# A change to a kernel

A Trainium2 kernel in raw Bass for eight cores. Each change is traced through the code before it is run; then its result is given, and at the end why.

## The reference

~~~python
import jax, jax.numpy as jnp
from jax import lax
import numpy as np
D_MODEL = 1024
BATCH = 4
SEQ = 8192
DEPTH = 1
ATT_HEADS = 8
ATT_KV_HEADS = 2
ATT_HEAD_DIM = 64
WINDOW = 128
ATT_BLOCK = 128
RET_HEADS = 4
RET_QK_DIM = 64
RET_V_DIM = 128
RET_CHUNK = 128
ROT_BASE = 10000.0
ATT_WIDTH = ATT_HEADS * ATT_HEAD_DIM
ATT_KV_WIDTH = ATT_KV_HEADS * ATT_HEAD_DIM
RET_QK_WIDTH = RET_HEADS * RET_QK_DIM
RET_WIDTH = RET_HEADS * RET_V_DIM
MIX_WIDTH = ATT_WIDTH + RET_WIDTH
IN_SPLITS = (ATT_WIDTH, ATT_KV_WIDTH, ATT_KV_WIDTH, ATT_WIDTH,
             RET_QK_WIDTH, RET_QK_WIDTH, RET_WIDTH, RET_WIDTH)
IN_WIDTH = sum(IN_SPLITS)
RMS_EPS = 1e-6
GN_EPS = 1e-6
NEG_INF = -1e30
kernel_name = "hymba_swa_sink_retention_hybrid"
def rmsnorm(x, g):
    xf = x.astype(jnp.float32)
    y = xf * lax.rsqrt(jnp.mean(xf * xf, axis=-1, keepdims=True) + RMS_EPS)
    return (y * g.astype(jnp.float32)).astype(x.dtype)
def sliding_window_attention(q, k, v, sinks):
    B, S = q.shape[0], q.shape[1]
    N = S // ATT_BLOCK
    G = ATT_HEADS // ATT_KV_HEADS
    q = q.reshape(B, N, ATT_BLOCK, ATT_KV_HEADS, G, ATT_HEAD_DIM)
    k = k.reshape(B, N, ATT_BLOCK, ATT_KV_HEADS, ATT_HEAD_DIM)
    v = v.reshape(B, N, ATT_BLOCK, ATT_KV_HEADS, ATT_HEAD_DIM)
    def with_prev(t):
        prev = jnp.concatenate([jnp.zeros_like(t[:, :1]), t[:, :-1]], axis=1)
        return jnp.concatenate([prev, t], axis=2)
    kk, vv = with_prev(k), with_prev(v)
    scale = ATT_HEAD_DIM ** -0.5
    s = jnp.einsum('bnqhgd,bnkhd->bnhgqk', q, kk).astype(jnp.float32) * scale
    qi = jnp.arange(ATT_BLOCK)[:, None]
    kj = jnp.arange(2 * ATT_BLOCK)[None, :]
    diff = qi + ATT_BLOCK - kj
    band = (diff >= 0) & (diff < WINDOW)
    in_cur = kj >= ATT_BLOCK
    blk = jnp.arange(N)[:, None, None]
    valid = band[None] & ((blk > 0) | in_cur[None])
    s = jnp.where(valid[None, :, None, None], s, NEG_INF)
    sink = jnp.broadcast_to(
        sinks.astype(jnp.float32).reshape(ATT_KV_HEADS, G)[None, None, :, :, None, None],
        s.shape[:-1] + (1,))
    p = jax.nn.softmax(jnp.concatenate([s, sink], axis=-1), axis=-1)[..., :-1]
    o = jnp.einsum('bnhgqk,bnkhd->bnqhgd', p.astype(v.dtype), vv)
    return o.reshape(B, S, ATT_WIDTH)
def rotate_pairs(t, cos, sin):
    B, S, H, D = t.shape
    tf = t.astype(jnp.float32).reshape(B, S, H, D // 2, 2)
    a, b = tf[..., 0], tf[..., 1]
    c, s = cos[None, :, None, :], sin[None, :, None, :]
    out = jnp.stack([a * c - b * s, a * s + b * c], axis=-1)
    return out.reshape(B, S, H, D).astype(t.dtype)
def retention(q, k, v, gn_gain):
    B, S = q.shape[0], q.shape[1]
    C = RET_CHUNK
    N = S // C
    pos = jnp.arange(S, dtype=jnp.float32)
    theta = 1.0 / (ROT_BASE ** jnp.linspace(0.0, 1.0, RET_QK_DIM // 2, dtype=jnp.float32))
    ang = pos[:, None] * theta[None, :]
    cos, sin = jnp.cos(ang), jnp.sin(ang)
    q = rotate_pairs(q, cos, sin)
    k = rotate_pairs(k, cos, sin) * (RET_QK_DIM ** -0.5)
    log_gamma = jnp.log(1.0 - 2.0 ** (-5.0 - jnp.arange(RET_HEADS, dtype=jnp.float32)))
    idx = jnp.arange(C, dtype=jnp.float32)
    rel = idx[:, None] - idx[None, :]
    decay_in = jnp.where(rel >= 0, jnp.exp(log_gamma[:, None, None] * jnp.maximum(rel, 0.0)), 0.0)
    k_dec = jnp.exp(log_gamma[:, None] * (C - 1 - idx)[None, :])
    q_dec = jnp.exp(log_gamma[:, None] * (idx + 1)[None, :])
    chunk_decay = jnp.exp(log_gamma * C)
    q = q.reshape(B, N, C, RET_HEADS, RET_QK_DIM)
    k = k.reshape(B, N, C, RET_HEADS, RET_QK_DIM)
    v = v.reshape(B, N, C, RET_HEADS, RET_V_DIM)
    sc = jnp.einsum('bnchd,bnmhd->bnhcm', q, k) * decay_in[None, None]
    o_inner = jnp.einsum('bnhcm,bnmhe->bnche', sc, v)
    kv_chunk = jnp.einsum('bnmhd,bnmhe,hm->bnhde', k, v, k_dec).astype(jnp.float32)
    def step(state, kv):
        return state * chunk_decay[None, :, None, None] + kv, state
    init = jnp.zeros((B, RET_HEADS, RET_QK_DIM, RET_V_DIM), jnp.float32)
    _, prev = lax.scan(step, init, jnp.moveaxis(kv_chunk, 1, 0))
    prev = jnp.moveaxis(prev, 0, 1)
    o_cross = jnp.einsum('bnchd,bnhde,hc->bnche', q, prev, q_dec)
    o = (o_inner + o_cross).astype(jnp.float32).reshape(B, S, RET_HEADS, RET_V_DIM)
    mu = jnp.mean(o, axis=-1, keepdims=True)
    var = jnp.mean(jnp.square(o - mu), axis=-1, keepdims=True)
    o = (o - mu) * lax.rsqrt(var + GN_EPS)
    o = o.reshape(B, S, RET_WIDTH) * gn_gain.astype(jnp.float32)
    return o.astype(v.dtype)
def setup_inputs(seed: int = 0) -> dict:
    key = jax.random.key(seed)
    ks = jax.random.split(key, 8)
    x = jax.random.normal(ks[0], (BATCH, SEQ, D_MODEL), jnp.float32)
    norm_g = 1.0 + 0.02 * jax.random.normal(ks[1], (DEPTH, D_MODEL), jnp.float32)
    w_in = jax.random.normal(ks[2], (DEPTH, D_MODEL, IN_WIDTH), jnp.float32) * D_MODEL ** -0.5
    att_sinks = 0.5 * jax.random.normal(ks[3], (DEPTH, ATT_HEADS), jnp.float32)
    ret_gn_g = 1.0 + 0.02 * jax.random.normal(ks[4], (DEPTH, RET_WIDTH), jnp.float32)
    w_out = jax.random.normal(ks[5], (DEPTH, MIX_WIDTH, D_MODEL), jnp.float32) * MIX_WIDTH ** -0.5
    final_g = 1.0 + 0.02 * jax.random.normal(ks[6], (D_MODEL,), jnp.float32)
    return {"x": x, "norm_g": norm_g, "w_in": w_in, "att_sinks": att_sinks,
            "ret_gn_g": ret_gn_g, "w_out": w_out, "final_g": final_g}
def reference(x, norm_g, w_in, att_sinks, ret_gn_g, w_out, final_g):
    B, S = x.shape[0], x.shape[1]
    cuts = np.cumsum(IN_SPLITS)[:-1].tolist()
    for l in range(DEPTH):
        h = rmsnorm(x, norm_g[l])
        proj = jnp.einsum('bsd,de->bse', h, w_in[l])
        aq, ak, av, az, rq, rk, rv, rz = jnp.split(proj, cuts, axis=-1)
        a = sliding_window_attention(
            aq.reshape(B, S, ATT_HEADS, ATT_HEAD_DIM),
            ak.reshape(B, S, ATT_KV_HEADS, ATT_HEAD_DIM),
            av.reshape(B, S, ATT_KV_HEADS, ATT_HEAD_DIM),
            att_sinks[l]) * jax.nn.silu(az)
        r = retention(
            rq.reshape(B, S, RET_HEADS, RET_QK_DIM),
            rk.reshape(B, S, RET_HEADS, RET_QK_DIM),
            rv.reshape(B, S, RET_HEADS, RET_V_DIM),
            ret_gn_g[l]) * jax.nn.silu(rz)
        mix = jnp.concatenate([a, r], axis=-1)
        x = x + jnp.einsum('bse,ed->bsd', mix, w_out[l])
    return rmsnorm(x, final_g)
~~~

## The kernel

This version passes the check below. Parts that the changes do not touch are left out, as marked.

~~~python
import math
from contextlib import ExitStack
import numpy as np
import ml_dtypes
import concourse.bass as bass
import concourse.mybir as mybir
from concourse.bass_utils import run_bass_kernel_spmd
F32 = mybir.dt.float32
BF16 = mybir.dt.bfloat16
AF = mybir.ActivationFunctionType
ALU = mybir.AluOpType
AX = mybir.AxisListType
D = 1024
NCORES = 8
SEQ = 8192
HALF = SEQ // 2
CH = 128
RMS_EPS = 1e-6
# ... lines 19 to 26 stand in the diff
NX = 7
NTB = 5
# ... lines 29 to 43 stand in the diff
       "pv", "orr", "kv", "o0", "o1", "mt"]
)
class Passed:
    def __init__(self, e):
        self.e = e
        self.level = {}
    def wait_ge(self, sem, n):
        if n > self.level.get(sem.name, 0):
            self.e.wait_ge(sem, n)
            self.level[sem.name] = n
def build_program(NP, NM):
# ... lines 55 to 59 left out
    x_d = dram("x_all", [NT * CH, D], F32)
    cs_d = dram("cs_pre", [128, NP * 64], F32)
# ... lines 62 to 67 left out
    fg_d = dram("fg_rep", [128, D], F32)
    gn_d = dram("gn_col", [128, 4], F32)
    snk_d = dram("sinks_rep", [128, 8], F32)
    msk_d = dram("masks", [128, 512], BF16)
    cz_d = dram("causal01", [128, 512], F32)
    cd_d = dram("cdtab", [128, 256], F32)
    idb_d = dram("ident_bf", [128, 128], BF16)
    out_d = dram("out", [NM * CH, D], F32, kind="ExternalOutput")
    def sb(name, shape, dt):
        return es.enter_context(nc.sbuf_tensor(name, list(shape), dt))
    def slots(name, n, shape, dt):
        return [sb(f"{name}{i}", shape, dt) for i in range(n)]
    Wa = sb("Wa", [128, 8, WA], BF16)
    Wb = sb("Wb", [128, 8, WB], BF16)
# ... lines 82 to 84 left out
    fg_rep = sb("fg_rep_s", [128, D], F32)
    gn_col = sb("gn_col_s", [128, 8], F32)
    sinks = sb("sinks_s", [128, 8], F32)
    negsinkmax = sb("negsinkmax", [128, 1], F32)
    masks = sb("masks_s", [128, 512], BF16)
    causal = sb("causal_s", [128, 512], F32)
    cdtab = sb("cdtab_s", [128, 256], F32)
    ident_bf = sb("ident_bf_s", [128, 128], BF16)
    neghalf = sb("neghalf", [128, 8], F32)
    cst = sb("cst", [128, 8], F32)
    sinkmax = sb("sinkmax", [128, 1], F32)
    ones_bf = sb("ones_bf", [128, 128], BF16)
    sinks2 = sb("sinks2", [128, 8], F32)
    wstage = slots("wstage", NST, [128, WP], F32)
    xs = slots("xs", NX, [128, DE], F32)
    tb_all = sb("tb", [128, NTB * 512], F32)
    tb = [tb_all[:, i * 512:(i + 1) * 512] for i in range(NTB)]
    junk = sb("junk", [128, DE], BF16)
    stat = slots("stat", 4, [128, 4], F32)
    hm = slots("hh", 2, [128, D], BF16)
    hT = slots("hT", 2, [128, D], BF16)
    aqT = slots("aqT", 2, [128, 512], BF16)
    kTa = [[sb(f"kTa{i}_{g}", [128, 128], BF16) for g in range(2)] for i in range(NKV)]
    Vaug = slots("Vaug", NKV, [128, 2, 65], BF16)
    rotu = sb("rotu0", [128, 512], F32)
    rotw = sb("rotw0", [128, 512], F32)
    qkp_all = sb("qkp", [128, 2 * 1024 + 128], BF16)
    qkp = [qkp_all[:, i * 1024:(i + 1) * 1024] for i in range(2)]
    qkT = slots("qkT", 2, [128, 8, 128], BF16)
    rv = slots("rv", 3, [128, 512], BF16)
# ... lines 115 to 120 stand in the diff
    sqk = sb("sqk0", [128, 128], BF16)
    Mq = slots("Mq", 2, [128, 2], F32)
    Mk = slots("Mk", 3, [128, 2], F32)
    tmpc = slots("tmpc", 2, [128, 8], F32)
    negC = slots("negC", 2, [128, 2], F32)
    osq = sb("osq0", [128, 4, 132], F32)
    esk = slots("esk", 2, [128, 8], F32)
    scD = slots("scD", 2, [128, 512], BF16)
    Sst = sb("Sst", [128, 2, 128], F32)
# ... lines 130 to 132 left out
    gg = sb("gg0", [128, 512], F32)
    mix = slots("mix", 2, [128, D], BF16)
    mixT = slots("mixT", 2, [128, D], BF16)
# ... lines 136 to 138 left out
    NHS = len(ring)
    ring = [ring[(i - NP) % NHS] for i in range(NHS)]
    Gbf, GT = yy[0][:, 0:D].bitcast(BF16), yy[1][:, 0:D].bitcast(BF16)
    def hh(c):
        return ring[c % NHS] if c < NP else hm[(c - NP) % 2]
# ... lines 144 to 146 left out
    def ring_bank(j, k):
        return bank[RING[(2 * j + k) % 4]]
# ... lines 149 to 153 left out
    block = es.enter_context(nc.Block())
    def tbx(c):
        return (4, 0, 1, 2, 3)[(c - NP) % NTB]
    def hte_dve(c):
# ... lines 158 to 163 stand in the diff
        w = Passed(e)
# ... lines 165 to 171 stand in the diff
        def load_w(n):
            st, q, _ = w_piece(n)
            if n >= NST:
                free_stage(n - NST)
# ... lines 176 to 182 stand in the diff
                e.dma_start(out=st[:, 0:D], in_=wo_d[kb * 128:(kb + 1) * 128, :]).then_inc(q, 16)
        def free_stage(n):
# ... lines 185 to 194 stand in the diff
                w.wait_ge(s["wo"], n - 18 + 1)
        def load_tb(c):
            if c < NP + NTB:
                if c > NP:
                    w.wait_ge(s["rotw"], NP // 2 - 4 + c - NP)
# ... lines 200 to 236 stand in the diff
            e.dma_start_transpose(out=hT[c % 2][:].rearrange("p (k t) -> p k t", k=8), in_=hh(c)[:]).then_inc(s[f"th{c % 2}"], 16)
        def qk_transposed(m):
            w.wait_ge(s["qkb"], NP // 2 + m + 1)
            if m >= 2:
# ... lines 241 to 248 left out
        def store(m):
            w.wait_ge(s["fin"], m + 1)
            e.dma_start(out=out_d[m * CH:(m + 1) * CH, :], in_=yy[m % 2][:, 0:D]).then_inc(s[f"st{m % 2}"], 16)
        qk_transposed(0)
        rows_transposed(NP + 2)
        for n in range(20, 26):
            load_w(n)
# ... lines 256 to 275 left out
        e.wait_ge(s["st0"], 16 * n0)
        e.wait_ge(s["st1"], 16 * (NM - 1 - n0))
        e.wait_ge(s["sl0"], 16)
        e.wait_ge(s["sl1"], 16)
    def pe_program(e):
        w = Passed(e)
        def rows_of(c):
            if c < NP + NPE:
                w.wait_ge(s["hTe_d"], n_hte(c, True))
                w.wait_ge(s["hTe_a"], n_hte(c, False))
            else:
                w.wait_ge(s[f"th{c % 2}"], 16 * ((c - NP - NPE) // 2 + 1))
        def by_token(out, W, w0, n, c):
            for kb in range(8):
                last = e.matmul(out, lhsT=hT[c % 2][:, kb * 128:(kb + 1) * 128], rhs=W[:, kb, w0:w0 + n],
                                start=(kb == 0), stop=(kb == 7))
            return last
        def by_feature(out, W, w0, c):
            for kb in range(8):
                last = e.matmul(out, lhsT=W[:, kb, w0:w0 + 128], rhs=hT[c % 2][:, kb * 128:(kb + 1) * 128],
# ... lines 296 to 302 stand in the diff
            if c == 0:
                w.wait_ge(s["ident"], 16)
            pb = bank[c % 2].bitcast(BF16)
            for kb in range(8):
                last = e.transpose(pb[:, kb * 128:(kb + 1) * 128], hh(c)[:, kb * 128:(kb + 1) * 128], ident_bf[:])
            last.then_inc(s["tp"], 1)
        def prefix_keys(c):
            b = bank[RING[2 + (c // 2) % 2]]
            rows_of(c)
            if c == 0:
# ... lines 313 to 319 stand in the diff
                for half in range(2):
                    last = e.matmul(bank[3 + j * 2 + half],
                                    lhsT=qk_pre[(c // 2) % 4][:, (c % 2) * 256 + j * 128:(c % 2) * 256 + (j + 1) * 128],
                                    rhs=hh(c)[:, half * 512:(half + 1) * 512], start=(c == 0), stop=(c == NP - 1))
            last.then_inc(s["g"], 1)
        def key_value(c, b, done):
            by_feature(b[:, 0:128], Wa, A_AK, c)
            by_token(b[:, 128:256], Wa, A_AV, 128, c).then_inc(done, 1)
        for i in range(NP + 1):
            if i >= 5:
                prefix_state(i - 5)
# ... lines 331 to 337 stand in the diff
        transposes(NP + 1)
        def project(j):
# ... lines 340 to 351 stand in the diff
                w.wait_ge(s["rotw"], NP // 2)
                e.matmul(bank[7][:, 0:128], lhsT=ones_bf[:], rhs=sqk[:], start=True, stop=True).then_inc(s["nkp"], 1)
                rows_of(NP + 1)
# ... lines 355 to 368 stand in the diff
            elif j <= 3:
                w.wait_ge(s["Mk"], j + 1)
            else:
                w.wait_ge(s["yy1"], j - 3)
            by_token(ring_bank(j, 3), Wa, A_RV, 512, c).then_inc(s["rvp"], 1)
            w.wait_ge(s["sqq"], j + 1)
            e.matmul(ring_bank(j, 4)[:, 0:512], lhsT=ones_bf[:], rhs=sqq[:], start=True, stop=True).then_inc(s["nq"], 1)
# ... lines 376 to 381 stand in the diff
            by_token(ring_bank(j, 6), Wb, B_AZ, 512, c).then_inc(s["az"], 1)
            w.wait_ge(s["rv"], j + 1)
            by_token(ring_bank(j, 7), Wb, B_RZ, 512, c).then_inc(s["rz"], 1)
        def scores(m):
            x, y = pairs(m)
            w.wait_ge(s["aqT"], m + 1)
            for blk, first in ((0, x), (1, y)):
                slot = (NP + m - 1 + blk) % NKV
                if blk == 0:
                    if m == 0:
                        w.wait_ge(s["gte_d"], 1)
# ... lines 393 to 396 left out
                else:
                    w.wait_ge(s["kT"], 2 * (m + 2))
                    if m == 0:
                        w.wait_ge(s["s0"], 2)
# ... lines 401 to 404 left out
                for g in range(2):
# ... lines 406 to 408 left out
                    last = e.matmul(b, lhsT=kTa[slot][g][:], rhs=aqT[m % 2][:], start=not masked, stop=True)
                last.then_inc(s["sc0"] if blk == 0 else s["sc1"], 1)
        def retention_scores(m):
# ... lines 412 to 414 left out
            for j in range(2):
                for r in range(2):
                    q = r * 2 + j
                    last = e.matmul(b[:, q * 128:(q + 1) * 128], lhsT=qkT[m % 2][:, r * 4 + 2 + j, :],
                                    rhs=qkT[m % 2][:, r * 4 + j, :], start=True, stop=True)
            last.then_inc(s["scT"], 1)
        def values(m):
# ... lines 422 to 424 left out
            for g in range(2):
                for j in range(4):
                    for blk in range(2):
                        last = e.matmul(pair[:, g * 512 + j * 65:g * 512 + (j + 1) * 65],
# ... lines 429 to 431 left out
        def retention_out(m):
# ... lines 433 to 435 left out
            for j in range(2):
                for r in range(2):
# ... lines 438 to 441 left out
                    last = e.matmul(o, lhsT=qkT[m % 2][:, r * 4 + j, :], rhs=Sbf[m % 2][:, j, :], start=False, stop=True)
            last.then_inc(s["orr"], 1)
        def state(m):
            b = bank[pairs(m)[0] + 1]
            for j in range(2):
                for r in range(2):
                    q = r * 2 + j
                    last = e.matmul(b[:, j * 128:(j + 1) * 128],
# ... lines 450 to 452 left out
        def output(m):
# ... lines 454 to 458 left out
            for half in range(2):
# ... lines 460 to 468 left out
                for kb in range(8):
                    last = e.matmul(b, lhsT=mixT[m % 2][:, kb * 128:(kb + 1) * 128],
                                    rhs=Wo[:, kb, half * 512:(half + 1) * 512], start=(kb == 0), stop=(kb == 7))
                last.then_inc(s["o0"] if half == 0 else s["o1"], 1)
        def first_state_transposes():
            for j in range(2):
                w.wait_ge(s["gbf_a"], 2)
                w.wait_ge(s["gbf_d"], 2)
                pb = bank[3 + j].bitcast(BF16)
                for kb in range(8):
                    last = e.transpose(pb[:, kb * 128:(kb + 1) * 128],
                                       Gbf[:, j * 1024 + kb * 128:j * 1024 + (kb + 1) * 128], ident_bf[:])
                last.then_inc(s["gt"], 1)
        def first_state():
            for j in range(2):
                w.wait_ge(s["gte_d"] if j == 0 else s["gte_a"], 1)
                for kb in range(8):
                    last = e.matmul(bank[5][:, j * 256:(j + 1) * 256],
                                    lhsT=GT[:, j * 1024 + kb * 128:j * 1024 + (kb + 1) * 128],
                                    rhs=Wa[:, kb, A_RV:A_RV + 512].rearrange("p (r j e) -> p j r e", r=2, j=2)[:, j],
                                    start=(kb == 0), stop=(kb == 7))
            last.then_inc(s["gf"], 1)
# ... lines 491 to 496 stand in the diff
            if t == 0:
                project(1)
                first_state()
# ... lines 500 to 518 left out
        for kb in range(8):
            last = e.transpose(pb[:, kb * 128:(kb + 1) * 128], mix[m % 2][:, kb * 128:(kb + 1) * 128], ident_bf[:])
        last.then_inc(s["mt"], 1)
        output(NM - 1)
# ... lines 523 to 542 stand in the diff
                w.wait_ge(s[f"th{c % 2}"], 16 * ((c - 2 - NP - NPE) // 2 + 1))
            e.activation(out=hh(c)[:], in_=xs[c % NX][:, 0:D], func=AF.Copy, scale=stat[c % 4][:, 2:3]).then_inc(s["hh_a"], 1)
        def evict_rows(c):
            w.wait_ge(s["tp"], c + 1)
            if c >= 2:
                w.wait_ge(s["kp"], c - 1)
            e.activation(out=hT[c % 2][:], in_=bank[c % 2].bitcast(BF16)[:, 0:1024], func=AF.Copy).then_inc(s["hTe_a"], 1)
        def cast_keys(n):
            st, q, v = w_piece(n)
            w.wait_ge(q, v)
# ... lines 553 to 570 stand in the diff
            if kb < 4:
                e.activation(out=Wo[:, kb, :], in_=st[:, 0:D], func=AF.Copy).then_inc(s["wo"], 1)
            else:
                w.wait_ge(s["gnc"], 1)
                e.activation(out=Wo[:, kb, :], in_=st[:, 0:D], func=AF.Copy, scale=gn_col[:, kb:kb + 1]).then_inc(s["wo"], 1)
        def evict_queries(j):
            b = ring_bank(j, 0)
            w.wait_ge(s["aq"], j + 1)
            e.activation(out=aqT[j % 2][:], in_=b, func=AF.Copy).then_inc(s["aqT"], 1)
            e.activation(out=sqq[:], in_=b, func=AF.Square).then_inc(s["sqq"], 1)
        def evict_values(c, b):
            w.wait_ge(s["kT"], 2 * (c - NP + 2))
            e.activation(out=Vaug[c % NKV][:, :, 0:64], in_=b[:, 128:256].rearrange("p (g d) -> p g d", g=2),
                         func=AF.Copy).then_inc(s["va"], 1)
            e.activation(out=sqk[:], in_=b[:, 0:128], func=AF.Square).then_inc(s["sqk"], 1)
        def evict_rv(j):
            w.wait_ge(s["rvp"], j + 1)
            e.activation(out=rv[j % 3][:], in_=ring_bank(j, 3), func=AF.Copy).then_inc(s["rv"], 1)
        def gates(j):
            for gi in range(2):
                w.wait_ge(s["az"] if gi == 0 else s["rz"], j + 1)
                e.activation(out=gate[j % 2][:, gi * 512:(gi + 1) * 512], in_=ring_bank(j, 6 + gi), func=AF.Tanh,
                             scale=0.5).then_inc(s["tanh"], 1)
        def exponentials(m, blk):
            w.wait_ge(s["sc0"] if blk == 0 else s["sc1"], m + 1)
            w.wait_ge(s["negC"], m + 1)
            e.activation(out=PT[m % 2][blk][:], in_=two(pairs(m)[blk]), func=AF.Exp, bias=negC[m % 2][:, 0:1],
                         scale=ATT_SCALE).then_inc(s["exp0"] if blk == 0 else s["exp1"], 1)
        def sink(m):
            if m == 0:
                w.wait_ge(s["sk1"], 1)
            e.activation(out=esk[m % 2][:], in_=sinks2[:], func=AF.Exp, bias=negC[m % 2][:, 0:1], scale=1.0).then_inc(s["esk"], 1)
# ... lines 603 to 608 left out
        def state(m):
            if m == 0:
                w.wait_ge(s["s0"], 2)
            else:
                w.wait_ge(s["sst"], 2 * m)
            e.activation(out=Sbf[m % 2][:], in_=Sst[:], func=AF.Copy).then_inc(s["sbf"], 1)
        def square_y(m):
            w.wait_ge(s["yy1"], m + 1)
            if m >= 1:
                w.wait_ge(s["sqy"], m)
            w.wait_ge(s["sqx"], min(NT, NP + m + 6) if m < NM - 6 else NT)
            e.activation(out=junk[:, 0:D + 1], in_=yy[m % 2][:, 0:D + 1], func=AF.Square,
# ... lines 621 to 628 stand in the diff
            if not hte_dve(i):
# ... lines 630 to 637 stand in the diff
        rows(NP + NPE)
# ... lines 639 to 644 stand in the diff
            e.activation(out=Gbf[:, 2 * i * 512:(2 * i + 1) * 512], in_=bank[3 + 2 * i], func=AF.Copy).then_inc(s["gbf_a"], 1)
        gates(0)
        cast_out(0)
        evict_queries(1)
        w.wait_ge(s["gt"], 2)
        e.activation(out=GT[:, 1024:2048], in_=bank[4].bitcast(BF16)[:, 0:1024], func=AF.Copy).then_inc(s["gte_a"], 1)
        w.wait_ge(s["akav"], 2)
        evict_values(NP + 1, ring_bank(1, 1))
        for kb in range(1, 4):
            cast_out(kb)
        for t in range(NM):
# ... lines 656 to 669 left out
            if c < NT:
                rows(c)
# ... lines 672 to 681 left out
            elif t == 2:
                w.wait_ge(s["late5"], 16)
                e.activation(out=fg_rep[:], in_=fg_rep[:], func=AF.Copy, scale=math.sqrt(D)).then_inc(s["fgs"], 1)
        for m in range(NM - 3, NM):
            square_y(m)
# ... lines 687 to 697 stand in the diff
                w.wait_ge(s["kp"], c - 1)
            if c == NP + 1:
# ... lines 700 to 706 stand in the diff
            if kb >= 1:
                w.wait_ge(s["wv"], kb)
            e.tensor_reduce(out=vmean[:], in_=v, axis=AX.X, op=ALU.add).then_inc(s["rvsum"], 1)
            w.wait_ge(s["gs"], 1)
            w.wait_ge(s["rvsum"], kb + 1)
            e.tensor_scalar(out=vmean[:], in0=vmean[:], scalar1=col, scalar2=1.0 / 128, op0=ALU.mult,
                            op1=ALU.mult).then_inc(s["rvmean"], 1)
            w.wait_ge(s["rvmean"], kb + 1)
            e.scalar_tensor_tensor(out=Wa[:, kb, 0:512].rearrange("p (h e) -> p h e", h=4), in0=v, scalar=col,
                                   in1=vmean[:].unsqueeze(2).to_broadcast([128, 4, 128]), op0=ALU.mult,
                                   op1=ALU.subtract).then_inc(s["wv"], 1)
        def rotation(n, b, t3, u4, w4, outs, split):
# ... lines 719 to 721 left out
            w.wait_ge(s["qkb"], n)
            e.tensor_tensor(out=u4, in0=src, in1=cC.unsqueeze(2).to_broadcast([128, 8, 2, 32]), op=ALU.mult).then_inc(s["rotu"], 1)
            e.tensor_tensor(out=w4, in0=src, in1=cS.unsqueeze(2).to_broadcast([128, 8, 2, 32]), op=ALU.mult).then_inc(s["rotw"], 1)
            w.wait_ge(s["rotw"], n + 1)
            e.tensor_tensor(out=outs[0], in0=split(u4[:, :, 0, :]), in1=split(w4[:, :, 1, :]), op=ALU.subtract).then_inc(s["qka"], 1)
            e.tensor_tensor(out=outs[1], in0=split(w4[:, :, 0, :]), in1=split(u4[:, :, 1, :]), op=ALU.add).then_inc(s["qkb"], 1)
# ... lines 728 to 743 left out
                e.tensor_copy(out=kTa[c % NKV][g][g * 64:(g + 1) * 64, :], in_=b[g * 64:(g + 1) * 64, 0:128]).then_inc(s["kT"], 1)
# ... lines 745 to 748 left out
            e.tensor_reduce(out=Mq[j % 2][:, 0:1], in_=ring_bank(j, 4)[:, 0:512], axis=AX.X, op=ALU.max).then_inc(s["Mq"], 1)
# ... lines 750 to 825 left out
        def retention_mix(m):
            w.wait_ge(s["gpow"], m + 1)
            w.wait_ge(s["gg"], m + 1)
            e.tensor_tensor(out=mix[m % 2][:, 512:1024].rearrange("p (h e) -> p h e", h=4),
                            in0=gg[:].rearrange("p (h e) -> p h e", h=4),
                            in1=gns[m % 2][:, 8:12].unsqueeze(2).to_broadcast([128, 4, 128]), op=ALU.mult).then_inc(s["mixr"], 1)
        def residual(m):
            for half in range(2):
                w.wait_ge(s["o0"] if half == 0 else s["o1"], m + 1)
                if m >= 2:
                    w.wait_ge(s[f"st{m % 2}"], 16 * (m // 2))
                e.tensor_tensor(out=yy[m % 2][:, half * 512:(half + 1) * 512], in0=ring_bank(m + 3, 8 + half),
                                in1=xs[(NP + m) % NX][:, half * 512:(half + 1) * 512], op=ALU.add).then_inc(
                                    s["yy0"] if half == 0 else s["yy1"], 1)
        def finish(m):
            w.wait_ge(s["ypow"], m + 1)
            if m == 0:
                w.wait_ge(s["fgs"], 1)
            y = yy[m % 2]
            for a, z in ((0, D),) if m < NM - 1 else ((0, 512), (512, D)):
                e.scalar_tensor_tensor(out=y[:, a:z], in0=y[:, a:z], scalar=stat2[m % 2][:, 2:3], in1=fg_rep[:, a:z],
# ... lines 847 to 863 stand in the diff
        w.wait_ge(s["late0"], 16)
        e.tensor_scalar(out=gn_col[:, 4:8], in0=gn_col[:, 0:4], scalar1=0.5 * math.sqrt(128.0), scalar2=None,
                        op0=ALU.mult).then_inc(s["gnc"], 1)
        w.wait_ge(s["late1"], 16)
        e.tensor_scalar(out=sinks2[:], in0=sinks[:], scalar1=math.log(2.0), scalar2=None, op0=ALU.add).then_inc(s["sk1"], 1)
        e.tensor_reduce(out=sinkmax[:], in_=sinks[:], axis=AX.X, op=ALU.max).then_inc(s["sk2"], 1)
        w.wait_ge(s["sk2"], 1)
        e.tensor_scalar(out=negsinkmax[:], in0=sinkmax[:], scalar1=-1.0, scalar2=None, op0=ALU.mult).then_inc(s["sk3"], 1)
# ... lines 872 to 874 left out
        evict_keys(NP, ring_bank(0, 1))
        rotate_main(0)
        for i in range(2):
            w.wait_ge(s["g"], NP)
            e.tensor_copy(out=Gbf[:, (2 * i + 1) * 512:(2 * i + 2) * 512], in_=bank[4 + 2 * i]).then_inc(s["gbf_d"], 1)
# ... lines 880 to 887 left out
        e.tensor_copy(out=GT[:, 0:1024], in_=bank[3].bitcast(BF16)[:, 0:1024]).then_inc(s["gte_d"], 1)
# ... lines 889 to 938 left out
    def pool_program(e):
        w = Passed(e)
        e.memset(neghalf[:], -0.5)
        for x in xs[:-1]:
            e.memset(x[:, D:D + 1], math.sqrt(D * RMS_EPS))
        e.memset(xs[-1][:, D:D + 1], math.sqrt(D * RMS_EPS)).then_inc(s["ebias"], 1)
# ... lines 945 to 948 left out
                e.memset(kTa[i][g][:], 0.0)
            e.memset(Vaug[i][:], 2.0)
        for y in yy:
# ... lines 952 to 976 stand in the diff
            w.wait_ge(s["exp0"] if blk == 0 else s["exp1"], m + 1)
            sgn, op = (1, ALU.is_gt) if blk == 0 else (-1, ALU.is_ge)
            p = PT[m % 2][blk][:]
            e.affine_select(out=p, in_=p, pattern=[[0, 8], [-sgn, 128]], compare_op=op, fill=0.0, base=0,
                            channel_multiplier=sgn).then_inc(s["sel"], 1)
        def group_scale(m):
# ... lines 983 to 986 left out
            e.tensor_tensor(out=G[:, 8:12], in0=G[:, 0:4], in1=neghalf[:, 0:4], op=ALU.pow).then_inc(s["gpow"], 1)
        def out_scale(m):
            w.wait_ge(s["sqy"], m + 1)
            if m >= 2:
# ... lines 991 to 1008 stand in the diff
            band(t, 1)
            if t >= 3:
                out_scale(t - 3)
            if NP + t + 3 < NT:
                row_scale(NP + t + 3)
# ... lines 1014 to 1031 left out
def _prefix_tables(pos0_list):
# ... lines 1033 to 1035 left out
    cs = np.zeros((128, n_all, 2, 32), np.float32)
    dk = np.zeros((128, n_all, 4), np.float32)
# ... lines 1038 to 1043 left out
def _const_tables(pos0_list):
# ... lines 1045 to 1048 left out
    dk = gam[None, :] ** (127.0 - i[:, None]) / 8.0
# ... lines 1050 to 1059 left out
def _static_consts():
# ... lines 1061 to 1064 left out
    t4 = lambda a: np.tile(a, (1, 4))
    gam = 1.0 - 2.0 ** (-5.0 - np.arange(4, dtype=np.float64))
    cd = gam ** 128.0
    causal = np.concatenate([np.where(j <= i, 1.0 / cd[2 * jj + r], 0.0) for r in range(2) for jj in range(2)],
                            1).astype(np.float32)
    cdtab = np.zeros((128, 2, 128), np.float32)
    for r in range(2):
        for jj in range(2):
            cdtab[r * 64:(r + 1) * 64, jj] = cd[2 * jj + r]
    return dict(mp0=t4(mp0), mp=t4(mp), causal=causal, cdtab=cdtab.reshape(128, 256),
                ident=np.eye(128, dtype=np.float32))
def _prep_weights(w_in, w_out):
    w = np.asarray(w_in, np.float32)[0]
    cuts = np.cumsum([512, 128, 128, 512, 256, 256, 512, 512])[:-1]
    aq, ak, av, az, rq, rk, rv, rz = np.split(w, cuts, axis=1)
    p = _perm_ret_qk()
    rq, rk = rq[:, p], rk[:, p]
    ho = _head_order()
    rv, rz = rv[:, ho], rz[:, ho]
# ... lines 1084 to 1090 stand in the diff
def _core_inputs(xb, first_half, NP, NM, pos_main0, shared):
    main = xb[pos_main0:pos_main0 + NM * CH]
    if first_half:
        pre = np.zeros((NP * CH, D), np.float32)
# ... lines 1095 to 1100 left out
    masks = sc["mp0"] if first_half else sc["mp"]
    d = dict(shared["common"])
    d["x_all"] = np.ascontiguousarray(np.concatenate([pre, main], 0), dtype=np.float32)
    d["cs_pre"], d["dk_pre"] = _prefix_tables(pos0[:NP])
    d["tabs"] = _const_tables(pos0[NP:])
    d["masks"] = masks.astype(ml_dtypes.bfloat16)
    return d
def _shared(norm_g, w_in, att_sinks, ret_gn_g, w_out, final_g):
    sc = _static_consts()
    wk, wr, wo = _prep_weights(w_in, w_out)
# ... lines 1111 to 1119 left out
    NP = NM = HALF // CH
# ... lines 1121 to 1133 left out
~~~

## The check

Each version is built for the chip and then run in the instruction-level simulator with its race detector on. The run must end, and the outputs must be finite and agree with the reference within bounds. A version can fail by a data race, a semaphore race, a deadlock, NaN or inf, wrong values, a read of memory that it has not written, or a refusal by the build. The simulator fills memory that was never written with NaN and refuses most reads of bytes that still belong to an earlier tile.

## Change 1, to the kernel above

~~~diff
--- before.py
+++ after.py
@@ -19,8 +19,8 @@
 GN_EPS = 1e-6
 NEG = -30000.0
 ATT_SCALE = 64 ** -0.5
-A_RV, A_AK, A_AV, A_RQ, A_RK = 0, 512, 640, 768, 1024
-B_AQ, B_AZ, B_RZ = 0, 512, 1024
+A_RV, A_AK, A_AV, A_AQ = 0, 512, 640, 768
+B_AZ, B_RZ, B_RQ, B_RK = 0, 512, 1024, 1280
 WA = 1280
 WB = 1536
 WP = 1280
@@ -29,15 +29,16 @@
 NST = 3
 NKV = 4
 NPE = 2
+NHD = 3
 DE = D + 8
 SEMS = (
     [f"xl{i}" for i in range(NX)] + [f"tl{i}" for i in range(NTB)] + [f"ws{i}" for i in range(NST)]
-    + ["th0", "th1", "tq0", "tq1", "tm0", "tm1", "st0", "st1", "sl0", "sl1", "ident", "gcol", "cs0", "cs1", "dkt",
+    + ["th0", "th1", "tq0", "tq1", "tm0", "tm1", "st0", "st1", "sl0", "sl1", "ident", "gcol", "cs0", "cs1", "cs2", "cs3", "dkt",
        "late0", "late1", "late2", "late3", "late4", "late5"]
-    + ["setup", "ebias", "gen", "rstd", "sel", "gpow", "ypow"]
+    + ["setup", "ebias", "hh_p", "gen", "rstd", "sel", "gpow", "ypow"]
     + ["sqx", "hh_a", "hTe_a", "wk", "wb", "wa", "wo", "gbf_a", "gte_a", "fgs", "aqT", "sqq", "va", "sqk", "rv", "tanh", "esk",
        "exp0", "exp1", "osq", "sbf", "sqy"]
-    + ["gs", "hh_d", "hTe_d", "rvsum", "rvmean", "wv", "rotu", "rotw", "qka", "qkb", "gbf_d", "gte_d", "s0", "gnc", "sk1", "sk2", "sk3",
+    + ["gs", "hh_d", "rr", "dkr", "hTe_d", "rvsum", "rvmean", "wv", "rotu", "rotw", "qka", "qkb", "gbf_d", "gte_d", "s0", "gnc", "sk1", "sk2", "sk3",
        "kT", "Mq", "scD", "gaz", "grz", "Mk", "t1", "t2", "negC", "den", "rec", "ga", "mixa", "gg", "sst", "gns",
        "mixr", "mixTe", "yy0", "yy1", "fin"]
     + ["tp", "kp", "akav_p", "g", "gt", "gf", "aq", "nkp", "akav", "rqrk", "rvp", "nq", "scT", "az", "rz", "nk", "sc0", "sc1",
@@ -115,6 +116,9 @@
     gate_all = sb("gate", [128, 2048], F32)
     gate = [gate_all[:, i * 1024:(i + 1) * 1024] for i in range(2)]
     dkt = sb("dkt", [128, NP * 4], F32)
+    dkr = sb("dkr", [128, 4 * 8], F32)
+    ssq = sb("ssq", [128, 8], F32)
+    rr = sb("rr", [128, 8], F32)
     PT = [[sb(f"PT{i}_{u}", [128, 1024], BF16) for u in range(2)] for i in range(2)]
     qk_pre = [PT[1][i // 2][:, (i % 2) * 512:(i % 2 + 1) * 512] for i in range(4)]
     sqq = sb("sqq0", [128, 512], BF16)
@@ -158,6 +162,12 @@
         return c % 3 != 2
     def n_hte(c, dve):
         return sum(1 for i in range(c + 1) if hte_dve(i) == dve)
+    def piece_after(c):
+        return 2 + (c - 5) // 5 * 2 + (c % 5 == 3) if c >= 5 and c % 5 in (1, 3) else None
+    def wait_rows(w, c):
+        w.wait_ge(s["hh_d"], min(c + 1, NHD) + max(0, c + 1 - NP))
+        if c >= NHD:
+            w.wait_ge(s["hh_p"], min(c + 1, NP) - NHD)
     def w_piece(n):
         return wstage[n % NST], s[f"ws{n % NST}"], 16 * (n // NST + 1)
     def sp_program(e):
@@ -165,7 +175,8 @@
         def load_x(c):
             if c >= NX:
                 if c - NX < NP:
-                    w.wait_ge(s["hh_d"], c - NX + 1)
+                    wait_rows(w, c - NX)
+                    w.wait_ge(s["sqx"], c - NX + 1)
                 else:
                     w.wait_ge(s["yy1"], c - NX - NP + 1)
             e.dma_start(out=xs[c % NX][:, 0:D], in_=x_d[c * CH:(c + 1) * CH, :]).then_inc(s[f"xl{c % NX}"], 16)
@@ -176,7 +187,7 @@
             if n < 2:
                 e.dma_start(out=st[:, 0:1024], in_=wk_d[:, n * 1024:(n + 1) * 1024]).then_inc(q, 16)
             elif n < 18:
-                kb, part = (n - 2) // 2, (n - 2) % 2
+                kb, part = (n - 2) % 8, (n - 2) // 8
                 e.dma_start(out=st[:, :], in_=wr_d[kb * 128:(kb + 1) * 128, part * WP:(part + 1) * WP]).then_inc(q, 16)
             else:
                 kb = n - 18
@@ -185,10 +196,10 @@
             if n < 2:
                 w.wait_ge(s["wk"], 4 * (n + 1))
             elif n < 18:
-                kb, part = (n - 2) // 2, (n - 2) % 2
+                kb, part = (n - 2) % 8, (n - 2) // 8
                 if part == 0:
                     w.wait_ge(s["wv"], kb + 1)
-                    w.wait_ge(s["wa"], 2 * (kb + 1))
+                    w.wait_ge(s["wa"], kb + 1)
                 else:
                     w.wait_ge(s["wb"], kb + 1)
             else:
@@ -200,37 +211,35 @@
             else:
                 w.wait_ge(s["rotw"], NP // 2 + c - NTB - NP + 1)
             e.dma_start(out=tb[tbx(c)], in_=tab_d[(c - NP) * CH:(c - NP + 1) * CH, :]).then_inc(s[f"tl{tbx(c)}"], 16)
+        def load_cs(i):
+            e.dma_start(out=gate_all[:, i * 512:(i + 1) * 512], in_=cs_d[:, i * 512:(i + 1) * 512]).then_inc(s[f"cs{i}"], 16)
+        load_x(0)
         e.dma_start(out=ident_bf[:, :], in_=idb_d[:, :]).then_inc(s["ident"], 16)
         e.dma_start(out=g_col[:, :], in_=g_d[:, :]).then_inc(s["gcol"], 16)
         load_w(0)
         load_w(1)
-        load_x(0)
         load_x(1)
-        e.dma_start(out=gate_all[:, 0:1024], in_=cs_d[:, 0:1024]).then_inc(s["cs0"], 16)
         e.dma_start(out=dkt[:, :], in_=dk_d[:, :]).then_inc(s["dkt"], 16)
-        for c in range(2, 5):
+        load_cs(0)
+        for c in range(2, NP + NPE):
             load_x(c)
-        load_w(2)
-        nw = 3
-        for c in range(5, NP + NPE):
-            load_x(c)
-            if c % 2 == 0 and nw < 18:
-                load_w(nw)
-                nw += 1
-            if c == 12:
-                e.dma_start(out=gate_all[:, 1024:2048], in_=cs_d[:, 1024:2048]).then_inc(s["cs1"], 16)
-            if c == 28:
-                for i, (t, d) in enumerate(((gn_col[:, 0:4], gn_d), (sinks, snk_d), (cdtab, cd_d), (masks, msk_d),
-                                            (causal, cz_d), (fg_rep, fg_d))):
-                    e.dma_start(out=t[:, :], in_=d[:, :]).then_inc(s[f"late{i}"], 16)
-        while nw < 20:
-            load_w(nw)
-            nw += 1
+            if piece_after(c) is not None:
+                load_w(piece_after(c))
+            if c in (7, 14, 21):
+                load_cs(c // 7)
+        for n in range(14, 18):
+            load_w(n)
         load_tb(NP)
+        for i, (t, d) in enumerate(((gn_col[:, 0:4], gn_d), (sinks, snk_d), (cdtab, cd_d), (masks, msk_d),
+                                    (causal, cz_d))):
+            e.dma_start(out=t[:, :], in_=d[:, :]).then_inc(s[f"late{i}"], 16)
         load_x(NP + 2)
         load_tb(NP + 1)
         load_x(NP + 3)
         load_tb(NP + 2)
+        load_w(18)
+        load_w(19)
+        e.dma_start(out=fg_rep[:, :], in_=fg_d[:, :]).then_inc(s["late5"], 16)
         def rows_transposed(c):
             w.wait_ge(s["hh_a"], c - NP - NPE + 1)
             w.wait_ge(s["rz"], c - 2 - NP + 1)
@@ -296,7 +305,7 @@
                                 start=(kb == 0), stop=(kb == 7))
             return last
         def transposes(c):
-            w.wait_ge(s["hh_d"], c + 1)
+            wait_rows(w, c)
             if c >= 2:
                 w.wait_ge(s["hTe_d"], n_hte(c - 2, True))
                 w.wait_ge(s["hTe_a"], n_hte(c - 2, False))
@@ -313,7 +322,7 @@
                 w.wait_ge(s["wk"], 8)
             if c % 2 == 0 and c >= 4:
                 w.wait_ge(s["rotw"], c // 2 - 1)
-            by_token(b[:, (c % 2) * 256:(c % 2 + 1) * 256], Wa, A_RK, 256, c).then_inc(s["kp"], 1)
+            by_token(b[:, (c % 2) * 256:(c % 2 + 1) * 256], Wb, B_RK, 256, c).then_inc(s["kp"], 1)
         def prefix_state(c):
             w.wait_ge(s["qkb"], c // 2 + 1)
             for j in range(2):
@@ -331,7 +340,7 @@
             transposes(i)
             if i >= 1:
                 prefix_keys(i - 1)
-        w.wait_ge(s["wa"], 16)
+        w.wait_ge(s["wa"], 8)
         w.wait_ge(s["rotw"], NP // 2 - 1)
         key_value(NP - 1, bank[2], s["akav_p"])
         prefix_state(NP - 4)
@@ -340,12 +349,10 @@
             c = NP + j
             b = ring_bank(j, 0)
             rows_of(c)
-            if j == 0:
-                w.wait_ge(s["wb"], 8)
-            else:
+            if j >= 1:
                 w.wait_ge(s["gaz"], j)
             for q in range(4):
-                last = by_feature(b[:, q * 128:(q + 1) * 128], Wb, B_AQ + q * 128, c)
+                last = by_feature(b[:, q * 128:(q + 1) * 128], Wa, A_AQ + q * 128, c)
             last.then_inc(s["aq"], 1)
             if j == 0:
                 w.wait_ge(s["sqk"], 1)
@@ -355,14 +362,8 @@
             else:
                 w.wait_ge(s["grz"], j)
             key_value(c, ring_bank(j, 1), s["akav"])
-            if j == 0:
-                w.wait_ge(s["kT"], 2)
-                w.wait_ge(s["va"], 1)
-            elif j <= 3:
-                w.wait_ge(s["Mq"], j)
-            else:
-                w.wait_ge(s["yy0"], j - 3)
-            by_token(ring_bank(j, 2), Wa, A_RQ, 512, c).then_inc(s["rqrk"], 1)
+            if j > 0:
+                queries_keys(j)
             if j == 0:
                 w.wait_ge(s["Mk"], 1)
                 w.wait_ge(s["wv"], 8)
@@ -376,6 +377,16 @@
             w.wait_ge(s["kT"], 2 * (j + 2))
             w.wait_ge(s["sqk"], j + 2)
             e.matmul(ring_bank(j, 5)[:, 0:128], lhsT=ones_bf[:], rhs=sqk[:], start=True, stop=True).then_inc(s["nk"], 1)
+        def queries_keys(j):
+            if j == 0:
+                w.wait_ge(s["kT"], 2)
+                w.wait_ge(s["va"], 1)
+                w.wait_ge(s["wb"], 8)
+            elif j <= 3:
+                w.wait_ge(s["Mq"], j)
+            else:
+                w.wait_ge(s["yy0"], j - 3)
+            by_token(ring_bank(j, 2), Wb, B_RQ, 512, NP + j).then_inc(s["rqrk"], 1)
         def gates(j):
             c = NP + j
             w.wait_ge(s["rotw"], NP // 2 + j + 1)
@@ -491,6 +502,7 @@
         project(0)
         for c in range(NP - 3, NP):
             prefix_state(c)
+        queries_keys(0)
         gates(0)
         first_state_transposes()
         for t in range(NM):
@@ -523,20 +535,22 @@
     def act_program(e):
         w = Passed(e)
         def square_x(c):
-            sx, st = c % NX, c % 4
+            sx = c % NX
             w.wait_ge(s[f"xl{sx}"], 16 * (c // NX + 1))
             if c == 0:
                 w.wait_ge(s["ebias"], 1)
-            if c >= 4:
-                w.wait_ge(s["rstd"], c - 3)
+            if 8 <= c < NP + 8:
+                w.wait_ge(s["rr"], (c - 8) // 2 + 1)
+            elif c >= NP + 8:
+                w.wait_ge(s["rstd"], c - 7 - NP)
             if c >= 1:
                 w.wait_ge(s["sqx"], c)
             if c >= NP + 6:
                 w.wait_ge(s["sqy"], c - NP - 5)
             e.activation(out=junk[:, 0:D + 1], in_=xs[sx][:, 0:D + 1], func=AF.Square,
-                         accum_out=stat[st][:, 0:1]).then_inc(s["sqx"], 1)
+                         accum_out=ssq[:, c % 8:c % 8 + 1]).then_inc(s["sqx"], 1)
         def rows(c):
-            w.wait_ge(s["rstd"], c + 1)
+            w.wait_ge(s["rstd"], c + 1 - NP)
             if c < NP + NPE + 2:
                 w.wait_ge(s["tp"], c - 1)
             else:
@@ -553,18 +567,17 @@
             w.wait_ge(s["gs"], 1)
             for i in range(4):
                 kb = n * 4 + i
-                e.activation(out=Wa[:, kb, A_RK:WA], in_=st[:, i * 256:(i + 1) * 256], func=AF.Copy,
+                e.activation(out=Wb[:, kb, B_RK:WB], in_=st[:, i * 256:(i + 1) * 256], func=AF.Copy,
                              scale=g_col[:, kb:kb + 1]).then_inc(s["wk"], 1)
         def cast_rest(n):
             st, q, v = w_piece(n)
-            kb, part = (n - 2) // 2, (n - 2) % 2
+            kb, part = (n - 2) % 8, (n - 2) // 8
             col = g_col[:, kb:kb + 1]
             w.wait_ge(q, v)
-            if part == 1:
-                e.activation(out=Wb[:, kb, 256:WB], in_=st[:, :], func=AF.Copy, scale=col).then_inc(s["wb"], 1)
-            else:
-                e.activation(out=Wa[:, kb, 512:1024], in_=st[:, 512:1024], func=AF.Copy, scale=col).then_inc(s["wa"], 1)
-                e.activation(out=Wb[:, kb, 0:256], in_=st[:, 1024:1280], func=AF.Copy, scale=col).then_inc(s["wa"], 1)
+            if part == 0:
+                e.activation(out=Wa[:, kb, A_AK:WA], in_=st[:, A_AK:WA], func=AF.Copy, scale=col).then_inc(s["wa"], 1)
+            else:
+                e.activation(out=Wb[:, kb, 0:B_RK], in_=st[:, :], func=AF.Copy, scale=col).then_inc(s["wb"], 1)
         def cast_out(kb):
             st, q, v = w_piece(18 + kb)
             w.wait_ge(q, v)
@@ -621,8 +634,8 @@
                          accum_out=stat2[m % 2][:, 0:1]).then_inc(s["sqy"], 1)
         square_x(0)
         cast_keys(0)
+        cast_keys(1)
         square_x(1)
-        cast_keys(1)
         square_x(2)
         square_x(3)
         for i in range(NP + NPE):
@@ -630,8 +643,10 @@
                 evict_rows(i)
             if i + 4 < NP + NPE:
                 square_x(i + 4)
-            if i % 2 == 0 and 2 <= i <= 32:
-                cast_rest(2 + (i - 2) // 2)
+                if piece_after(i + 4) is not None:
+                    cast_rest(piece_after(i + 4))
+        for n in range(14, 16):
+            cast_rest(n)
         w.wait_ge(s["akav_p"], 1)
         evict_values(NP - 1, bank[2])
         square_x(NP + NPE)
@@ -639,6 +654,8 @@
         evict_queries(0)
         w.wait_ge(s["akav"], 1)
         evict_values(NP, ring_bank(0, 1))
+        for n in range(16, 18):
+            cast_rest(n)
         evict_rv(0)
         for i in range(2):
             w.wait_ge(s["g"], NP)
@@ -687,11 +704,29 @@
     def dve_program(e):
         w = Passed(e)
         def rows(c):
-            w.wait_ge(s["rstd"], c + 1)
-            if c >= NHS:
+            if c >= NP:
+                w.wait_ge(s["rstd"], c + 1 - NP)
                 w.wait_ge(s["g"], c - NHS + 1)
-            e.tensor_scalar(out=hh(c)[:], in0=xs[c % NX][:, 0:D], scalar1=stat[c % 4][:, 2:3], scalar2=None,
-                            op0=ALU.mult).then_inc(s["hh_d"], 1)
+                e.tensor_scalar(out=hh(c)[:], in0=xs[c % NX][:, 0:D], scalar1=stat[c % 4][:, 2:3], scalar2=None,
+                                op0=ALU.mult).then_inc(s["hh_d"], 1)
+            else:
+                w.wait_ge(s[f"xl{c % NX}"], 16 * (c // NX + 1))
+                e.tensor_copy(out=hh(c)[:], in_=xs[c % NX][:, 0:D]).then_inc(s["hh_d"], 1)
+        def norm_squared(p):
+            w.wait_ge(s["sqx"], 2 * p + 2)
+            if p >= 4:
+                w.wait_ge(s["dkr"], p - 3)
+            q = 2 * p % 8
+            e.reciprocal(out=rr[:, q:q + 2], in_=ssq[:, q:q + 2]).then_inc(s["rr"], 1)
+        def key_scale(p):
+            w.wait_ge(s["rr"], p + 1)
+            w.wait_ge(s["dkt"], 16)
+            if p >= 4:
+                w.wait_ge(s["gen"], 2 * (p - 3))
+            q = 2 * p % 8
+            e.tensor_tensor(out=dkr[:, q * 4:q * 4 + 8].rearrange("p (c h) -> p c h", c=2),
+                            in0=dkt[:, p * 8:p * 8 + 8].rearrange("p (c h) -> p c h", c=2),
+                            in1=rr[:, q:q + 2].unsqueeze(2).to_broadcast([128, 2, 4]), op=ALU.mult).then_inc(s["dkr"], 1)
         def evict_rows(c):
             w.wait_ge(s["tp"], c + 1)
             if c >= 2:
@@ -700,7 +735,7 @@
                 w.wait_ge(s["akav_p"], 1)
             e.tensor_copy(out=hT[c % 2][:], in_=bank[c % 2].bitcast(BF16)[:, 0:1024]).then_inc(s["hTe_d"], 1)
         def centred_values(kb):
-            st, q, n = w_piece(2 + 2 * kb)
+            st, q, n = w_piece(2 + kb)
             col = g_col[:, kb:kb + 1]
             v = st[:, 0:512].rearrange("p (h e) -> p h e", h=4)
             w.wait_ge(q, n)
@@ -847,17 +882,24 @@
                                        op0=ALU.mult, op1=ALU.mult).then_inc(s["fin"], 1)
         w.wait_ge(s["gcol"], 16)
         e.tensor_scalar(out=g_col[:, :], in0=g_col[:, :], scalar1=math.sqrt(D), scalar2=None, op0=ALU.mult).then_inc(s["gs"], 1)
-        rows(0)
-        rows(1)
+        for c in range(NHD):
+            rows(c)
+        norm_squared(0)
+        key_scale(0)
         for i in range(NP + NPE):
-            if i + 2 < NP + NPE:
+            if NP <= i + 2 < NP + NPE:
                 rows(i + 2)
+            if i % 2 == 0 and i + 3 < NP:
+                norm_squared(i // 2 + 1)
             if hte_dve(i):
                 evict_rows(i)
+            if i % 2 == 0 and i + 3 < NP:
+                key_scale(i // 2 + 1)
+            n = piece_after(i + 2)
+            if n is not None and n < 10:
+                centred_values(n - 2)
             if i >= 2 and i % 2 == 0:
                 rotate_prefix((i - 2) // 2)
-            if i % 4 == 2 and i <= 30:
-                centred_values((i - 2) // 4)
         w.wait_ge(s["akav_p"], 1)
         w.wait_ge(s["setup"], 1)
         evict_keys(NP - 1, bank[2])
@@ -952,25 +994,29 @@
             e.memset(y[:, D:D + 1], math.sqrt(D * RMS_EPS))
         e.memset(osq[:, :, 128:129], 128 * GN_EPS)
         e.memset(qkp_all[:], 0.0).then_inc(s["setup"], 1)
+        def rows(c):
+            w.wait_ge(s[f"xl{c % NX}"], 16 * (c // NX + 1))
+            if c >= NHS:
+                w.wait_ge(s["g"], c - NHS + 1)
+            e.tensor_copy(out=hh(c)[:], in_=xs[c % NX][:, 0:D]).then_inc(s["hh_p"], 1)
         def row_scale(c):
             w.wait_ge(s["sqx"], c + 1)
-            if c >= 4:
-                if c - 4 < NP + NPE:
-                    w.wait_ge(s["hh_d"], c - 3)
-                else:
-                    w.wait_ge(s["hh_a"], c - 3 - NP - NPE)
+            if NP <= c - 4 < NP + NPE:
+                wait_rows(w, c - 4)
+            elif c - 4 >= NP + NPE:
+                w.wait_ge(s["hh_a"], c - 3 - NP - NPE)
             st = stat[c % 4]
-            e.tensor_tensor(out=st[:, 2:3], in0=st[:, 0:1], in1=neghalf[:, 0:1], op=ALU.pow).then_inc(s["rstd"], 1)
+            e.tensor_tensor(out=st[:, 2:3], in0=ssq[:, c % 8:c % 8 + 1], in1=neghalf[:, 0:1], op=ALU.pow).then_inc(s["rstd"], 1)
         def prefix_table(p):
             c = 2 * p
-            w.wait_ge(s["cs0"] if c < 16 else s["cs1"], 16)
-            w.wait_ge(s["dkt"], 16)
+            w.wait_ge(s[f"cs{c // 8}"], 16)
+            w.wait_ge(s["dkr"], p + 1)
             if p >= 4:
                 w.wait_ge(s["rotw"], p - 3)
             for k in range(2):
                 o = tb[p % 4][:, k * 256:(k + 1) * 256].rearrange("p (c h i) -> p c h i", c=2, h=4)
                 cs = gate_all[:, c * 64:(c + 2) * 64].rearrange("p (c k i) -> p k c i", c=2, k=2)[:, k]
-                dk = dkt[:, c * 4:(c + 2) * 4].rearrange("p (c h) -> p c h", c=2)
+                dk = dkr[:, c % 8 * 4:c % 8 * 4 + 8].rearrange("p (c h) -> p c h", c=2)
                 e.tensor_tensor(out=o, in0=cs.unsqueeze(2).to_broadcast([128, 2, 4, 32]),
                                 in1=dk.unsqueeze(3).to_broadcast([128, 2, 4, 32]), op=ALU.mult).then_inc(s["gen"], 1)
         def band(m, blk):
@@ -991,18 +1037,17 @@
                 w.wait_ge(s["fin"], m - 1)
             st = stat2[m % 2]
             e.tensor_tensor(out=st[:, 2:3], in0=st[:, 0:1], in1=neghalf[:, 0:1], op=ALU.pow).then_inc(s["ypow"], 1)
-        w.wait_ge(s["ebias"], 1)
-        row_scale(0)
-        row_scale(1)
+        for c in range(NHD, 5):
+            rows(c)
         prefix_table(0)
-        row_scale(2)
-        row_scale(3)
-        prefix_table(1)
-        for i in range(NP + NPE):
-            if i + 4 <= NP + NPE:
-                row_scale(i + 4)
-            if i % 2 == 0 and i // 2 + 2 < NP // 2:
-                prefix_table(i // 2 + 2)
+        for i in range(NP):
+            if i + 5 < NP:
+                rows(i + 5)
+            if i % 2 == 0 and i + 2 < NP:
+                prefix_table(i // 2 + 1)
+            if i >= NP - 2:
+                row_scale(i + 2)
+        row_scale(NP + 2)
         for t in range(NM):
             if t > 0:
                 band(t, 0)
@@ -1084,7 +1129,7 @@
     aqp = np.concatenate([np.concatenate([aq[:, j * 64:(j + 1) * 64], aq[:, (j + 4) * 64:(j + 5) * 64]], 1)
                           for j in range(4)], 1)
     wk = np.ascontiguousarray(rk.reshape(8, 128, 256).transpose(1, 0, 2)).reshape(128, 2048)
-    wr = np.ascontiguousarray(np.concatenate([rv, ak, av, rq, aqp, az, rz], 1))
+    wr = np.ascontiguousarray(np.concatenate([rv, ak, av, aqp, az, rz, rq], 1))
     wo = np.asarray(w_out, np.float32)[0]
     wo = np.ascontiguousarray(np.concatenate([wo[:512], wo[512:][ho]], 0))
     return wk, wr, wo
~~~

### Trace

1. Hunks in order.
 - Offsets: aq moves to Wa at 768, and rq/rk move to Wb at 1024/1280. New semaphores are cs2, cs3, hh_p, rr and dkr. NHD=3.
 - New SBUF: dkr [128,32], ssq [128,8], rr [128,8]. Together that is 192 bytes per partition.
 - Helpers `piece_after` and `wait_rows`. `load_x` gains a wait on sqx.
 - Weight pieces are renumbered: part 0 is n=2..9 and part 1 is n=10..17. `free_stage` counts follow.
 - SP order: cs comes in four loads, the late tables move, and pieces 14..19 load at the end.
 - PE: `transposes` waits through `wait_rows`, `prefix_keys` reads Wb, aq reads Wa, and `queries_keys` is split out with (0) after the last prefix states.
 - ACT: squares accumulate to ssq, `rows` counts rstd from NP, and the casts are regrouped.
 - DVE: `rows` copies for c<NP; `norm_squared` and `key_scale` are new; `centred_values` uses new piece numbers.
 - Pool: `rows` copies chunks 3..NP-1, `row_scale` runs only for c>=NP, and `prefix_table` reads dkr.
 - Host: wr order is rv, ak, av, aqp, az, rz, rq.

2. Do the weights land where they are read? Part 0 of wr is columns 0:1280: rv 512, ak 128, av 128, aqp 512. `Wa[:, kb, A_AK:WA]` takes st[:, 512:1280] into 512:1280, so aq sits at 768. Part 1 is az, rz and rq, 512+512+256=1280, cast to `Wb[:, kb, 0:B_RK]`, also 1280 wide. rk goes from wk to 1280:1536. `queries_keys` reads 512 columns from 1024, which is rq then rk. All widths agree.

3. Does the piece ring hang? `piece_after` gives c=6→2, 8→3, 11→4, 13→5, 16→6, 18→7, 21→8, 23→9, 26→10, 28→11, 31→12, 33→13. load_w(5) frees piece 2 with wv>=1 and wa>=1. ACT casts piece 2 at i=2 and DVE centres it at i=4, neither needing x 13. Middle: load_w(9) frees piece 6, kb=4, with wv>=5 and wa>=5; DVE reaches it at i=14. Last: load_w(17) frees piece 14, wb>=5, which ACT casts right after its loop. Pieces 16 and 17 are cast after `evict_values(NP, ...)`, whose producer key_value(NP) needs only Wa, and the new wait wb>=8 sits in queries_keys(0), later on PE. No cycle shows.

4. Is ssq or dkr overwritten early? Chunk 8 waits rr>=1, i.e. reciprocal of columns 0,1 done. Chunk 39 waits rr>=16, covering chunks 30,31. Chunk 40 waits rstd>=1, which read chunk 32's column 0. dkr columns for p=4 reuse p=0 after gen>=2, and each prefix_table makes two gen increments. norm_squared(4) waits dkr>=1 before it rewrites rr columns 0,1. All ordered.

5. Are the raw row copies ordered against loads? load_x(7) waits hh_d>=1 and sqx>=1 before it replaces xs[0]. load_x(12) replaces chunk 5: hh_d>=3, hh_p>=3, where Pool's third increment is chunk 5. load_x(38) replaces chunk 31: hh_p>=29, the last Pool row. The new operands are legal: the copies are SBUF to SBUF, and Pool touches no PSUM.

6. Where does normalisation now occur for the prefix? Previously DVE multiplied each row by stat[:, 2:3]. Now chunks 0..31 are copied raw. ssq holds sum x² + D·eps, about 1024, and rr is its reciprocal. The state is key times row, so both missing factors ssq^-0.5 are supplied at once by `in0=dkt..., in1=rr...`, and the table multiplies the keys. g_col still carries `scalar1=math.sqrt(D)`. The retention prefix is algebraically intact.

7. Has the prefix any other consumer? PE runs `key_value(NP - 1, bank[2], s["akav_p"])` after its loop. It reads hT[(NP-1)%2] = hT[1], evicted from the transpose of hh(31). NP = HALF // CH = 4096/128 = 32, so chunk 31 satisfies NHD <= 31 < NP and was written by Pool's plain `e.tensor_copy(out=hh(c)[:], in_=xs[c % NX][:, 0:D])`. Both evict_rows variants are plain copies. So this attention K and V are raw x times 32·g·W.

8. Does anything multiply them back? `evict_values(NP - 1, bank[2])` is `func=AF.Copy` with no scale, into Vaug, and squares the raw key into sqk. The printed key copy, `e.tensor_copy(out=kTa[...]...)`, has no scale either. No row_scale call takes chunk 31: Pool calls it with i+2 for i>=30, i.e. 32 and 33, then 34 onward. The factor rr reaches only dkr. By contrast main chunk 32 goes through DVE `rows` with stat, so its K and V carry rstd.

9. Size of the error: x has unit variance, so ssq^-0.5 is about 1/32. K and V of the previous block are about 32 times too large. On first-half cores the prefix is zeros and nothing shows. On the four second-half cores main chunk 0 reads slot NP-1 with real data, so the damage is certain on every schedule.

10. What form does it take? The exp bias negC derives from Mq and Mk, the maxima of key and query square sums obtained by `lhsT=ones_bf[:]` over 128 partitions; the lines joining them are left out. A normal square sum is around 128, with maxima somewhat above. Raw keys give about 1024 times that. If the bound is a product of norms, it is near 32·180/8, about 700, where it was near 22. Raw scores have spread about 32 and reach perhaps 160; main-block scores and sinks are a few units. Then exp(160-700) and exp(sink-700) are zero in fp32, so PT, esk and the denominator are all zero. The den and rec semaphores indicate a reciprocal of that sum: inf, and 0·inf is NaN. With a milder bound the rows would instead be finite and wrong.

11. Remaining places: cs loads 512 columns each, chunks 8i..8i+7, and prefix_table waits cs[c//8], correctly. `late5` is still loaded before fgs. The ring reuse wait `g >= c-NHS+1` is carried into Pool's rows. The early copies by DVE and Pool need only xl, so removal of rstd there costs no order.

12. Weighing: the counts, slots and ring waits trace cleanly. The certain fault is that chunk 31's attention keys and values lost their row normalisation while only retention's dkr received a replacement. The forecast is a failed run with a zero softmax denominator for main chunk 0 on second-half cores, giving NaN, with finite wrong values as the lesser possibility because the bound's lines are left out.

Verdict before the run: it produces NaN or inf (chance of passing: 4 in 100).

### Result

The version produced NaN or inf.

~~~text
NonfiniteError: den0 has 65536 nonfinite elements, 100%
~~~

## Trying a fix

Steps 7 to 10 found it: chunk 31 feeds `key_value(NP - 1, ...)` unnormalised. `den0`, likely the denominator tile of even main chunks, shows step 10's zero softmax sum, 65536 elements, 100%. Chunk 31 needs its row factor back, and its `dkr` must then omit `rr`.

~~~diff
--- before.py
+++ after.py
@@ -166,7 +166,7 @@
         return 2 + (c - 5) // 5 * 2 + (c % 5 == 3) if c >= 5 and c % 5 in (1, 3) else None
     def wait_rows(w, c):
-        w.wait_ge(s["hh_d"], min(c + 1, NHD) + max(0, c + 1 - NP))
+        w.wait_ge(s["hh_d"], min(c + 1, NHD) + max(0, c + 2 - NP))
         if c >= NHD:
-            w.wait_ge(s["hh_p"], min(c + 1, NP) - NHD)
+            w.wait_ge(s["hh_p"], min(c + 1, NP - 1) - NHD)
     def w_piece(n):
         return wstage[n % NST], s[f"ws{n % NST}"], 16 * (n // NST + 1)
@@ -540,8 +540,8 @@
             if c == 0:
                 w.wait_ge(s["ebias"], 1)
-            if 8 <= c < NP + 8:
+            if 8 <= c < NP + 7:
                 w.wait_ge(s["rr"], (c - 8) // 2 + 1)
-            elif c >= NP + 8:
-                w.wait_ge(s["rstd"], c - 7 - NP)
+            elif c >= NP + 7:
+                w.wait_ge(s["rstd"], c - 6 - NP)
             if c >= 1:
                 w.wait_ge(s["sqx"], c)
@@ -551,5 +551,5 @@
                          accum_out=ssq[:, c % 8:c % 8 + 1]).then_inc(s["sqx"], 1)
         def rows(c):
-            w.wait_ge(s["rstd"], c + 1 - NP)
+            w.wait_ge(s["rstd"], c + 2 - NP)
             if c < NP + NPE + 2:
                 w.wait_ge(s["tp"], c - 1)
@@ -705,6 +705,6 @@
         w = Passed(e)
         def rows(c):
-            if c >= NP:
-                w.wait_ge(s["rstd"], c + 1 - NP)
+            if c >= NP - 1:
+                w.wait_ge(s["rstd"], c + 2 - NP)
                 w.wait_ge(s["g"], c - NHS + 1)
                 e.tensor_scalar(out=hh(c)[:], in0=xs[c % NX][:, 0:D], scalar1=stat[c % 4][:, 2:3], scalar2=None,
@@ -725,7 +725,10 @@
                 w.wait_ge(s["gen"], 2 * (p - 3))
             q = 2 * p % 8
-            e.tensor_tensor(out=dkr[:, q * 4:q * 4 + 8].rearrange("p (c h) -> p c h", c=2),
-                            in0=dkt[:, p * 8:p * 8 + 8].rearrange("p (c h) -> p c h", c=2),
-                            in1=rr[:, q:q + 2].unsqueeze(2).to_broadcast([128, 2, 4]), op=ALU.mult).then_inc(s["dkr"], 1)
+            n = 2 if p < NP // 2 - 1 else 1
+            e.tensor_tensor(out=dkr[:, q * 4:q * 4 + 4 * n].rearrange("p (c h) -> p c h", c=n),
+                            in0=dkt[:, p * 8:p * 8 + 4 * n].rearrange("p (c h) -> p c h", c=n),
+                            in1=rr[:, q:q + n].unsqueeze(2).to_broadcast([128, n, 4]), op=ALU.mult).then_inc(s["dkr"], 1)
+            if n == 1:
+                e.tensor_copy(out=dkr[:, q * 4 + 4:q * 4 + 8], in_=dkt[:, p * 8 + 4:p * 8 + 8]).then_inc(s["dkr"], 1)
         def evict_rows(c):
             w.wait_ge(s["tp"], c + 1)
@@ -888,5 +891,5 @@
         key_scale(0)
         for i in range(NP + NPE):
-            if NP <= i + 2 < NP + NPE:
+            if NP - 1 <= i + 2 < NP + NPE:
                 rows(i + 2)
             if i % 2 == 0 and i + 3 < NP:
@@ -1002,5 +1005,5 @@
         def row_scale(c):
             w.wait_ge(s["sqx"], c + 1)
-            if NP <= c - 4 < NP + NPE:
+            if NP - 1 <= c - 4 < NP + NPE:
                 wait_rows(w, c - 4)
             elif c - 4 >= NP + NPE:
@@ -1011,5 +1014,5 @@
             c = 2 * p
             w.wait_ge(s[f"cs{c // 8}"], 16)
-            w.wait_ge(s["dkr"], p + 1)
+            w.wait_ge(s["dkr"], p + 1 if p < NP // 2 - 1 else p + 2)
             if p >= 4:
                 w.wait_ge(s["rotw"], p - 3)
@@ -1042,9 +1045,9 @@
         prefix_table(0)
         for i in range(NP):
-            if i + 5 < NP:
+            if i + 5 < NP - 1:
                 rows(i + 5)
             if i % 2 == 0 and i + 2 < NP:
                 prefix_table(i // 2 + 1)
-            if i >= NP - 2:
+            if i >= NP - 3:
                 row_scale(i + 2)
         row_scale(NP + 2)
~~~

DVE scales chunk 31 by `stat`, and its table takes `dkt` alone, so attention and retention each get one factor per operand. `rstd` and `hh_d` gain one count and `hh_p` loses one; all printed waits follow, including chunk 39's reuse of `ssq`. Pool reaches `row_scale(31)` after table 15, so no cycle shows. The risks are a left-out wait on these counts and a second fault that the NaN hid. Chance of passing: 84 in 100.

The patched version passed the check.

The pass bears out that chunk 31 needed its row factor, and that the moved counts of `rstd`, `hh_d`, `hh_p` and `dkr` agree; the patched version was not run on a chip. It cures the fault. It gives up the raw copy of chunk 31, whose row now waits for its own square sum. Reading `den0` as the softmax denominator remains a guess at left-out lines, and no hunk was tested alone. The message does not count the zero softmax sum itself, since a zero is finite: the nonfinite elements it counts fit step 10's reciprocal of that sum.

## Why change 1 failed

A factor common to a row may leave that row only if each product made from it gets the factor back or a later step cancels it. Retention takes it in the key table; the change gives it back nowhere on the printed path to attention's keys and values. Before the change, DVE's multiply by `stat[c % 4][:, 2:3]` scaled every prefix row ahead of all its readers. A chip would be harmed too: the missing factor is in the program's own arithmetic (not run).

The trace in hindsight. The forecast was right. Steps 7 and 8 decided it: chunk 31 has a second consumer, and `rr` reaches only `dkr`. The recount holds: `piece_after` 6→2 to 33→13, `hh_p` 29 for chunk 31, `rr` 16 for chunk 39, 1024/32 for the scale, 32·180/8 = 720 for "about 700".

Step 10 rested on left-out lines for `negC` and the reciprocal, and on a guessed maximum of 180. The run's message settles its open choice between NaN or inf and finite wrong values, and the pass of the patched version ties it to chunk 31's factor. Neither prints the intermediate zero itself. Step 8's reading of the key copy covers the printed line only.

To carry over. When a change takes a per-row normalisation off the rows and folds it into one consumer's table, list every consumer of each row, the boundary chunk above all, and check that each still receives the factor once for every time the row enters its product: twice for retention's key times row, once for attention's key and once for its value.
